# A change to a kernel

A Trainium2 kernel in raw Bass. Each change is traced through the code before it is run; then its result is given, and at the end why.

## The inputs

From the reference program:

~~~python
D_MODEL = 1024
BATCH = 1
SEQ = 512
DEPTH = 1
ATT_PATTERNS = ((128, 1), (512, 4), (2048, 16))
ATT_GROUPS = len(ATT_PATTERNS)
ATT_HEADS = 8
ATT_HEAD_DIM = 64
ATT_WIDTH = ATT_HEADS * ATT_HEAD_DIM
ATT_BLOCK = 128
RWKV_WIDTH = D_MODEL
RWKV_HEAD_DIM = 64
RWKV_HEADS = RWKV_WIDTH // RWKV_HEAD_DIM
DECAY_LORA = 64
AAA_LORA = 64
GATE_LORA = 160
D_FF = 2816
CONV_WIDTH = 3
N_BRANCHES = 2
ATT_IN = ATT_GROUPS * 3 * ATT_WIDTH
RWKV_IN = 3 * RWKV_WIDTH + DECAY_LORA + AAA_LORA + GATE_LORA
GATE_IN = N_BRANCHES * D_MODEL
N_IN = ATT_IN + RWKV_IN + GATE_IN
RMS_EPS = 1e-6
GN_EPS = 64e-5
CHUNK = 64
Q_BLOCK = 128
MLA_HEADS = 8
MLA_NOPE = 64
MLA_ROPE = 32
MLA_QK = MLA_NOPE + MLA_ROPE
MLA_V = 64
Q_LORA = 256
KV_LORA = 128
ROPE_BASE = 10000.0
CA_HEADS = 8
CA_HEAD_DIM = 64
LEFT_CHUNKS = 8
BAND = (LEFT_CHUNKS + 1) * CHUNK
MAX_REL = 256
MLA_WIDTH = MLA_HEADS * MLA_V
CA_WIDTH = CA_HEADS * CA_HEAD_DIM
N_GROUPS = 4
EXPERTS_PER_GROUP = 8
TOP_K = 2
EXPERT_FF = 256
def setup_inputs(seed=0):
    out = dict(first_inputs(seed))
    for name, value in second_inputs(seed + 1).items():
        if name != "x":
            out[name + "_2"] = value
    return out
def setup_inputs(seed=0):
    import zlib
    import numpy as np
    out = dict(_drawn_inputs(seed))
    spreads = {}
    factors = {'norm1_w': 2.967,
     'b_gate': 4.536,
     'w2': 7.34,
     'a0': 4.233,
     'k_k': 4.53,
     'k_a': 3.9,
     'lnx_w': 4.505,
     'lnx_b': 7.19,
     'conv_b': 3.769,
     'g_mix_2': 4.79,
     'g_q_2': 8.0,
     'g_kv_2': 8.0,
     'b_rg_2': 18.691,
     'b_re_2': 17.972,
     'g_final_2': 7.793,
     'g_ffn_2': 5.404}
    for name, (base, spread) in spreads.items():
        noise = np.random.default_rng([zlib.crc32(name.encode()), seed]).standard_normal(out[name].shape)
        drawn = base * np.exp(spread * noise) if base else spread * noise
        out[name] = __import__('jax').numpy.asarray(drawn.astype(out[name].dtype))
    for name, factor in factors.items():
        out[name] = (out[name] * factor).astype(out[name].dtype)
    return out
~~~

## The kernel

This version passes the check below. Parts that the changes do not touch are left out, as marked.

~~~python
from contextlib import ExitStack
import numpy as np
import concourse.bass as bass
from concourse import mybir
F32 = mybir.dt.float32
F32R = mybir.dt.float32r
I32 = mybir.dt.int32
ACT = mybir.ActivationFunctionType
ALU = mybir.AluOpType
AX = mybir.AxisListType
P = 128
T = 512
D = 1024
KT = D // P
R = 4
SLOT = 2048
# ... lines 17 to 70 left out
PHASES = [("ada1", 3), ("lora", 2), ("rkv", 12), ("rw_out", 8), ("qk", 12), ("v", 6), ("at_gate", 4), ("at_out", 4), ("w_o", 4),
          ("up", 22), ("down", 12), ("in2", 9), ("lat2", 14), ("mla_out", 8), ("band_out", 8),
          ("w_out2", 4), ("moe", 96)]
FIRST, _n = {}, 0
for _name, _k in PHASES:
    FIRST[_name] = _n
# ... lines 77 to 81 left out
GATE_BANKS, OUT_BANKS = (1, 3), (0, 2, 4, 5)
PRODUCTS = [("lora", "A"), ("ssq", "A"), ("bonus", "D"), ("tv", "A"), ("tat", "A"), ("tbh", "A"), ("tkh", "A"),
# ... lines 84 to 101 left out
        self.eng, self.sem, self.n, self.off = eng, sem, 0, 0
# ... lines 103 to 108 left out
def build(nc, a, stop=99):
    with ExitStack() as ctx:
        offset_of = {}
        def sb(name, shape, dt=F32):
            offset_of[name] = -(-nc.sbuf_base // 32) * 32
            return ctx.enter_context(nc.sbuf_tensor(name, shape, dt))
        def sem(name):
            return ctx.enter_context(nc.semaphore(name))
        ring = sb("ring", [P, R, SLOT])
# ... lines 118 to 122 left out
        arena = sb("arena", [P, 37888])
        ps = ctx.enter_context(nc.psum_tensor("ps", [P, 8, 512], F32))
        def area(at, *dims):
            n = int(np.prod(dims))
            v = arena[:, at:at + n]
# ... lines 128 to 141 left out
        FIRST_ON_PE = FIRST["lora"]
        FIRST_W = [area(i * SLOT, KT, 256) for i in range(8 - FIRST_ON_PE)]
        FIRST_SUM = area(10240, 8 - FIRST_ON_PE, 256)
        RT, Y0 = area(0, 8, T), area(4096, 8, T)
# ... lines 146 to 157 left out
        VT = area(12288, 4, 1536)
        masks = area(18432, 1792)
        near, every4, every16 = masks[:, 0:256], masks[:, 256:768], masks[:, 768:1280]
        xT = area(0, KT, T)
        cvt = [[area(16384 + (s * 2 + i) * T, T) for i in range(2)] for s in range(2)]
        sil = area(18432, 2, T)
        def rounded(name, at, *shape):
            return nc.alloc_sbuf_tensor_at(name, [P, *shape], F32R, offset=at)
        H_HIGH = rounded("h_high", offset_of["arena"] + 19456 * 4, KT, T)
        H1_HIGH = rounded("h1_high", offset_of["arena"] + 24320 * 4, KT, T)
# ... lines 168 to 173 stand in the diff
        W_LOW = rounded("w_low", offset_of["ring"], R, SLOT)
        QL, KV = area(4096, 2, T), area(5120, T)
        KR, KRS = area(5632, T), area(6144, T)
        QA, KA = area(6656, 8, T), area(10752, 8, T)
        VA = area(14848, 4, T)
        QB, KB, VB = area(16896, 4, T), area(18944, 4, T), area(20992, 4, T)
        BT = area(23040, 8, T)
        CH = area(27136, T)
        COS, SIN = area(27648, T), area(28160, T)
        PROB2 = [[area(28672 + (2 * i + e) * T, T) for e in range(2)] for i in range(2)]
# ... lines 184 to 192 left out
        OUT_W_HIGH = ([rounded(f"w_small_{i}", offset_of["arena"] + (13824 + i * 1024) * 4, SLOT // 2)[:, :] for i in range(2)]
                      + [rounded(f"w_large_{i}", offset_of["arena"] + (16896 + i * SLOT) * 4, SLOT)[:, :] for i in range(2)])
        OA_HIGH = [rounded(f"oa_high_{k}", offset_of["arena"] + at * 4, T)[:, :] for k, at in enumerate((12800, 13312, 15872, 16384))]
        OA_LOW = rounded("oa_low", offset_of["arena"] + 31232 * 4, 4, T)
        OB_HIGH, OB_LOW = [rounded("ob_" + n, offset_of["arena"] + at * 4, 4, T) for n, at in (("high", 25088), ("low", 33280))]
        H3_HIGH = rounded("h3_high", offset_of["arena"] + 20992 * 4, KT, T)
        M2_HIGH, M2_LOW = [rounded("merged2_" + n, offset_of["arena"] + at * 4, KT, T) for n, at in (("high", 27136), ("low", 6656))]
# ... lines 200 to 204 left out
        def out_weight(i):
            m = FIRST["mla_out"] + 4 + i
            size = SLOT // 2 if i < 4 or (i < 12 and i % 2 == 1) else SLOT
            high = OUT_W_HIGH[i % 2 + (2 if i >= 4 else 0)]
            return m, high[:, 0:size], ring[:, m % R, 0:size], W_LOW[:, m % R, 0:size]
        H4_HIGH, H4_LOW = [rounded("h4_" + n, offset_of["arena"] + at * 4, KT, T) for n, at in (("high", 6656), ("low", 10752))]
        IN2_W_HIGH = [rounded(f"in2_w_high_{i}", offset_of["arena"] + at * 4, SLOT)[:, :] for i, at in enumerate((14848, 28672))]
        def in2_weight(i):
            m = FIRST["in2"] + i
            size = SLOT // 2 if i == 2 else SLOT
            return m, IN2_W_HIGH[i % 2][:, 0:size], ring[:, m % R, 0:size], W_LOW[:, m % R, 0:size]
        H2T = area(4096, 4, D)
        H2_HIGH = rounded("h2_high", offset_of["hT"], 4, D)
        H2_LOW = rounded("h2_low", offset_of["arena"] + 4096 * 4, 4, D)
        PICKS = rounded("picks", offset_of["arena"] + 10240 * 4, 2, 4, 2 * SLOTS)
# ... lines 220 to 232 left out
        SEL, F1, F2 = [area(15136 + 128 * i_, 4, 32) for i_ in range(3)]
# ... lines 234 to 236 left out
        WGT, ROW0, RANK2, RANK_IN, WGT_IN = [area(15804 + 8 * i_, 8) for i_ in range(5)]
        GY, GX = area(16384, 8, D), area(24576, 4, D)
        EXPERT_W = [ring[:, (FIRST["moe"] + i) % R, :] for i in range(R)] + [area(28672 + i * SLOT, SLOT) for i in range(2)]
        SECOND_W = [area(at + i * SLOT, SLOT) for at, count in ((16384, 4), (32768, 2)) for i in range(count)]
# ... lines 241 to 248 left out
        full = [sem(f"full{i}") for i in range(R)]
        half_done = sem("half_done")
        freed = {"A": sem("freed_by_act"), "D": sem("freed_by_dve")}
        act_link, dve_link, pool_link = sem("act_link"), sem("dve_link"), sem("pool_link")
        got_const, got_x, got_lora, got_g2, got_masks, got_x1 = [sem(n) for n in (
            "got_const", "got_x", "got_lora", "got_g2", "got_masks", "got_x1")]
        squared, summed, rooted, normed = sem("squared"), sem("summed"), sem("rooted"), sem("normed")
        first_full = [sem(f"first_block_loaded_{i}") for i in range(8 - FIRST_ON_PE)]
        first_summed, first_columned, first_scaled = sem("first_summed"), sem("first_columns_made"), sem("first_scaled")
        consts_made, columned = sem("consts_made"), sem("columns_made")
        ada_full, ada_used = [sem("ada_even_loaded"), sem("ada_odd_loaded")], sem("ada_used")
        scaled = sem("scaled")
        logged = sem("logarithm_made")
        lora_ready = sem("lora_ready")
        made = sem("made")
        emptA, emptD = sem("emptied_by_act"), sem("emptied_by_dve")
        chan, cum, decay, maskp = sem("chan_ready"), sem("cum_ready"), sem("decay_ready"), sem("masked_by_pool")
        stepped, state_ready = sem("stepped"), sem("state_ready")
# ... lines 267 to 272 stand in the diff
        gate_ready, lat_gate = sem("gate_ready"), sem("latent_gate_ready")
        scored, masked, peaked, probbed, turned, turnedS, weighed, outed, diag_made = [sem(n) for n in (
            "scored", "masked", "peaked", "probbed", "turned", "turned_copied", "weighed", "outed", "diagonal_made")]
        squares_added = sem("squares_added")
        ADDED_AT = {1: 0, 2: KT - 1, 4: 2 * (KT - 1)}
        norm_scaled, norm_applied = sem("norm_scaled"), sem("norm_applied")
        SCALED_AT, APPLIED_AT = {1: 0, 3: 8, 4: 16}, {1: 0, 2: 8, 3: 16, 4: 24}
        h_high, w_high, w_low = [sem(n) for n in ("h_high_made", "weights_high_made", "weights_low_made")]
        h1_high, h1_low, w_split, w1_high = [sem(n) for n in ("h1_high_made", "h1_low_made", "weights_split", "weights_cast")]
        convd, silud, hidd = sem("conv_scaled"), sem("silu_ready"), sem("hidden_ready")
        silu_c, got_bias, got_pos, got_router = sem("silu_c"), sem("got_bias"), sem("got_positions"), sem("got_router")
# ... lines 284 to 302 left out
        HALVES = {"lora": (0, 3), "rkv": (0, 24), "rw_out": (8, 8), "qk": (12, 12), "v": (6, 6),
# ... lines 304 to 306 left out
        BEFORE, na, nd = {}, 0, 0
        for ph, _k in PHASES:
            BEFORE[ph] = {"A": na, "D": nd}
            x_, y_ = HALVES.get(ph, (0, 0))
            na, nd = na + x_, nd + y_
        def full_value(m):
            up0, up1 = FIRST["up"], FIRST["up"] + 22
            ups = sum(1 for x in range(up0, min(m, up1 - 1) + 1) if x % R == m % R)
            return 16 * (m // R + 1 + ups)
        def drain_psum(pe, phase):
            for e in "AD":
                if BEFORE[phase][e]:
                    pe.wait_ge(freed[e], BEFORE[phase][e])
# ... lines 320 to 363 left out
        for parts_ in (parts1, parts_mla, parts_band):
            for i_, u_ in enumerate(pairs):
                TURNED.append(TURNED[-1] + 2 * -(-parts_(u_, i_)["tiles"] // 4))
                SCORED.append(SCORED[-1] + len(parts_(u_, i_)["scores"]))
        block = ctx.enter_context(nc.Block())
        @block.sync
        def _(sp):
# ... lines 371 to 374 left out
            def load(src, parts=P):
# ... lines 376 to 380 left out
                dst = ring[0:parts, m % R, 0:size].rearrange("p (k c) -> p k c", c=src.shape[2])
                sp.dma_start(dst, src).then_inc(full[m % R], 16)
# ... lines 383 to 392 left out
            sp.dma_start(W2A2[0:64, :], a["w2"]).then_inc(got_lora, 16)
            sp.dma_start(W2A2[64:128, :], a["a2"]).then_inc(got_lora, 16)
# ... lines 395 to 426 left out
            for i, c0 in enumerate(AFTER):
                load_ada(20 + i)
                load(wcols(a["w_in"], c0))
                if i == 3:
                    sp.wait_ge(half_done, 2 * FIRST["qk"])
# ... lines 432 to 443 left out
            def up_load(m, j):
                for g in range(2):
                    dst = ring[:, m % R, :].rearrange("p (g k c) -> p g k c", g=2, c=P)[:, g]
                    sp.dma_start(dst, upv[:, g, :, j]).then_inc(full[m % R], 8 * 2)
# ... lines 448 to 523 left out
        def _(pe):
            n = [0]
            def slot():
                m = n[0]
                n[0] += 1
                pe.wait_ge(full[m % R], full_value(m))
                return m
            def half(m, hf, bank, rhs, width=P, kts=KT, out=None, start=True, stop=True, inc=1, cols_=256, slot_=None):
                w = ring[:, m % R, 0:kts * cols_].rearrange("p (k c) -> p k c", c=cols_)
                dst = ps[0:width, bank, :] if out is None else out
                for k in range(kts):
                    mm = pe.matmul(dst, w[:, k, hf * P:hf * P + width], rhs(k),
                                   start=(start and k == 0), stop=(stop and k == kts - 1))
                mm.then_inc(half_done, inc)
            def wait_bank(phase, hh, who):
                cnt = who(hh)
# ... lines 540 to 554 left out
            def first_columns(j):
                m = slot()
                w = ring[:, m % R, :].rearrange("p (k c) -> p k c", c=256)
# ... lines 558 to 577 left out
            def h_(k):
                return hT[:, k, :]
            def h_applied(k):
                pe.wait_ge(normed, k + 1)
                return hT[:, k, :]
            if stop < 1:
                return
            drain_psum(pe, "lora")
            m = slot()
            half(m, 0, 0, h_applied)
# ... lines 588 to 593 stand in the diff
                made_n[0] += 1
                assert PNAMES[(i // 2) % len(PRODUCTS)] == name and i % 2 == s
                idx = (i // 2) % len(PRODUCTS)
                held = [(q, PNAMES[idx - 2])] if idx >= 2 else [(q, PNAMES[0])] if idx else [(q - 1, PNAMES[-1]), (q - 1, PNAMES[-2])]
                for pq, pn in held:
                    for e, sm in (("A", emptA), ("D", emptD)):
                        if pq >= 0 and e in PRODUCTS[PNAMES.index(pn)][1]:
                            pe.wait_ge(sm, emptied(pq, pn, s, e))
                for d in dep:
                    for e, sm in (("A", emptA), ("D", emptD)):
                        if e in PRODUCTS[PNAMES.index(d)][1]:
                            pe.wait_ge(sm, emptied(q, d, s, e))
                b = product_bank(name, s)
                last = body(b, 9 + 4 * s - b)
                last.then_inc(made, 1)
            def per_chunk(bank, terms):
                for c in range(NCH):
                    cc = slice(c * C, c * C + C)
                    for i, (l, x) in enumerate(terms):
                        for e in range(2):
                            r = slice(e * 64, e * 64 + 64)
                            mm = pe.matmul(ps[r, bank, cc], l[r, cc], x[r, 0:64] if x is eye64 else x[r, cc],
# ... lines 616 to 640 stand in the diff
                    pe.wait_ge(chan, 6 * q + 1 + s)
                    product(q, "ssq", s, lambda A, B: pe.matmul(ps[:, A, :], headones, tmp[s][10], start=True, stop=True))
                projected(m, 1, 3)
                m = slot()
                projected(m, 0, 4)
                projected(m, 1, 5)
                for s in range(2):
                    pe.wait_ge(chan, 6 * q + 3 + s)
                    product(q, "bonus", s, lambda A, B: pe.matmul(ps[:, A, :], headones, tmp[s][10], start=True, stop=True))
                pe.wait_ge(freed["D"], BEFORE["rkv"]["D"] + 6 * q + 6)
# ... lines 651 to 663 left out
                for li, b in enumerate(LEVELS):
# ... lines 665 to 701 left out
            drain_psum(pe, "rw_out")
            gate_at, gate_slot = [0], [0]
            def gate_matmuls(count):
                for g in range(gate_at[0], min(gate_at[0] + count, 64)):
                    i, k = divmod(g, KT)
                    if k == 0 and i % 2 == 0:
                        gate_slot[0] = slot()
                    if k == 0 and i >= 2:
                        pe.wait_ge(freed["A"], BEFORE["rw_out"]["A"] + i - 1)
                    w = ring[:, gate_slot[0] % R, :].rearrange("p (k c) -> p k c", c=256)
# ... lines 712 to 730 left out
            def y_state(j):
# ... lines 732 to 738 left out
                mm.then_inc(y_made, 1)
            def y_mean(j):
# ... lines 741 to 743 left out
                pe.matmul(ps[:, 0, :], headones, Y0[:, j, :], start=True, stop=True).then_inc(mean_made, 1)
# ... lines 745 to 749 left out
            def y_gate(j):
                b = 5 + 2 * (j % 2)
                if j >= 2:
                    pe.wait_ge(y_final, j - 1)
# ... lines 754 to 772 left out
            pe.wait_ge(y_final, 8)
            def out_slot(i):
                slot()
# ... lines 776 to 778 left out
            def out_half(w, hf, bank, pieces, first_piece):
                wl, wh = w
                n_ = len(pieces)
                for k, (_, high, low) in enumerate(pieces):
                    pe.wait_ge(piece_low, first_piece + k + 1)
                    for i_, (w_, x_) in enumerate(((wl, high), (wh, low), (wh, high))):
                        mm = pe.matmul(ps[:, bank, :], w_[:, k, hf * P:hf * P + P], x_,
                                       start=(k == 0 and i_ == 0), stop=(k == n_ - 1 and i_ == 2))
                mm.then_inc(half_done, 1)
            for g in range(4):
                m = slot()
                for hf in range(2):
# ... lines 791 to 797 stand in the diff
            def alternate(phase, hh):
                if hh >= 4:
                    e = "AD"[hh % 2]
                    pe.wait_ge(freed[e], BEFORE[phase][e] + (hh - 4) // 2 + 1)
            def split_slot():
                m = slot()
                pe.wait_ge(w_split, m - FIRST["qk"] + 1)
                return [v.rearrange("p (k c) -> p k c", c=256) for v in (W_LOW[:, m % R, :], W1_HIGH[:, m % 2, :])]
            def split_half(wl, wh, hf, bank):
                for k in range(KT):
                    for i_, (w_, x_) in enumerate(((wl, H1_HIGH), (wh, H_LOW), (wh, H1_HIGH))):
                        mm = pe.matmul(ps[:, bank, :], w_[:, k, hf * P:hf * P + P], x_[:, k, :],
                                       start=(k == 0 and i_ == 0), stop=(k == KT - 1 and i_ == 2))
                mm.then_inc(half_done, 1)
            drain_psum(pe, "qk")
            pe.wait_ge(h1_low, KT)
            for t in range(12):
                wl, wh = split_slot()
                for hf in range(2):
                    alternate("qk", 2 * t + hf)
                    split_half(wl, wh, hf, (2 * t + hf) % 4)
                columns_of(22 + t)
            def token_major(phase, count):
                drain_psum(pe, phase)
                for t in range(count):
                    wl, wh = split_slot()
                    for hf in range(2):
                        hh = 2 * t + hf
                        alternate(phase, hh)
                        for tt in range(2):
                            tok = (2 * hf + tt) * P
                            for k in range(KT):
                                for i_, (w_, x_) in enumerate(((wh, H_LOW), (wl, H1_HIGH), (wh, H1_HIGH))):
                                    mm = pe.matmul(ps[:, hh % 4, tt * 256:tt * 256 + 256], x_[:, k, tok:tok + P],
                                                   w_[:, k, :], start=(k == 0 and i_ == 0), stop=(k == KT - 1 and i_ == 2))
# ... lines 833 to 835 left out
            drain_psum(pe, "at_gate")
            for g in range(4):
                wl, wh = split_slot()
                for hf in range(2):
# ... lines 840 to 842 left out
                    split_half(wl, wh, hf, i % 4)
                if g < 2:
                    columns_of(40 + g)
            drain_psum(pe, "at_out")
            lat_at, lat_slot = [0], [0]
            def lat_gate_matmuls(count):
                for g in range(lat_at[0], lat_at[0] + count):
                    i, k = divmod(g, KT)
                    if k == 0 and i % 2 == 0:
                        lat_slot[0] = slot()
                    if k == 0 and i >= 1:
                        pe.wait_ge(freed["A"], BEFORE["mla_out"]["A"] + i)
                    w = ring[:, lat_slot[0] % R, :].rearrange("p (k c) -> p k c", c=256)
# ... lines 856 to 860 left out
            def attend(u0, parts_of, prob, probT, gates_beside=0):
                def scores(i):
                    pt = parts_of(pairs[i], i)
                    for x, (e, g, q_, k_, out, at, mask) in enumerate(pt["scores"]):
# ... lines 865 to 910 left out
            for g in range(4):
                m = slot()
                for hf in range(2):
# ... lines 914 to 916 left out
                    half(m, hf, i % 4, lambda k: OT1[k], kts=4)
            if stop < 4:
                return
            drain_psum(pe, "w_o")
            for t in range(4):
                m = slot()
                for hf in range(2):
                    hh = 2 * t + hf
                    if hh >= 4:
                        pe.wait_ge(freed["D"], BEFORE["w_o"]["D"] + hh - 3)
                    half(m, hf, hh % 4, lambda k: merged[:, k, :])
            norm_total(1)
            drain_psum(pe, "up")
            first = n[0]
            def up_slot(m, fv, hbase):
                pe.wait_ge(w_low, fv)
                for g in range(2):
                    wl, wh = [v.rearrange("p (g k c) -> p g k c", g=2, c=P)[:, g]
                              for v in (W_LOW[:, m % R, :], W_HIGH[:, (m - first) % 2, :])]
                    if hbase is not None:
                        pe.wait_ge(freed["D"], hbase + g)
                    for k in range(KT):
                        if m == first and g == 0:
                            applied(1, k)
                        for i_, (w_, x_) in enumerate(((wl, H_HIGH), (wh, H_LOW), (wh, H_HIGH))):
                            mm = pe.matmul(ps[:, (2 * (m - first) + g) % 4, :], w_[:, k, :], x_[:, k, :],
                                           start=(k == 0 and i_ == 0), stop=(k == KT - 1 and i_ == 2))
# ... lines 944 to 953 left out
            drain_psum(pe, "down")
            for mm_ in range(4):
                for part, kts in enumerate((8, 8, 6)):
                    m = n[0]
                    n[0] += 1
                    d = m - FIRST["down"]
                    pe.wait_ge(w_low, 22 + d + 1)
                    wl, wh = [v[:, 0:kts * 256].rearrange("p (k c) -> p k c", c=256) for v in (W_LOW[:, m % R, :], W_HIGH[:, d % 2, :])]
                    for hf in range(2):
                        hh = 2 * mm_ + hf
                        if hh >= 4 and part == 0:
                            pe.wait_ge(freed["D"], BEFORE["down"]["D"] + hh - 3)
                        for k in range(kts):
                            kt = part * 8 + k
                            x_low = HID_LOW[0][:, kt, :] if kt < 2 else HID_LOW[1][:, kt - 2, :]
                            for i_, (w_, x_) in enumerate(((wl, HID_HIGH[:, kt, :]), (wh, x_low), (wh, HID_HIGH[:, kt, :]))):
                                mm = pe.matmul(ps[:, hh % 4, :], w_[:, k, hf * P:hf * P + P], x_,
                                               start=(kt == 0 and i_ == 0), stop=(kt == FT - 1 and i_ == 2))
# ... lines 972 to 976 left out
            drain_psum(pe, "in2")
            def in2_slot(i):
                slot()
# ... lines 980 to 983 left out
            for t in range(7):
                wl, wh = in2_slot(t)
                for hf in range(1 if t == 2 else 2):
                    alternate("in2", o)
                    for k in range(KT):
                        if o == 0:
                            applied(3, k)
                        for i_, (w_, x_) in enumerate(((wl, H4_HIGH), (wh, H4_LOW), (wh, H4_HIGH))):
                            mm = pe.matmul(ps[:, o % 4, :], w_[:, k, hf * P:hf * P + P], x_[:, k, :],
                                           start=(k == 0 and i_ == 0), stop=(k == KT - 1 and i_ == 2))
                    mm.then_inc(half_done, 2 if t == 2 else 1)
                    o += 1
            for t in range(7, 9):
                wl, wh = in2_slot(t)
                for hf in range(2):
                    alternate("in2", o)
                    for tt in range(2):
                        tok = (2 * hf + tt) * P
                        for k in range(KT):
                            for i_, (w_, x_) in enumerate(((wh, H4_LOW), (wl, H4_HIGH), (wh, H4_HIGH))):
                                mm = pe.matmul(ps[:, o % 4, tt * 256:tt * 256 + 256], x_[:, k, tok:tok + P], w_[:, k, :],
                                               start=(k == 0 and i_ == 0), stop=(k == KT - 1 and i_ == 2))
                    mm.then_inc(half_done, 1)
                    o += 1
            def token_slots(phase, o, count, src, kts):
                for t in range(count):
                    m = slot()
                    w = ring[:, m % R, 0:kts * 256].rearrange("p (k c) -> p k c", c=256)
# ... lines 1012 to 1025 left out
            drain_psum(pe, "lat2")
            o = 0
            for h in range(8):
                m = slot()
                for hf in range(2):
                    alternate("lat2", o)
                    half(m, hf, o % 4, lambda k: QL[:, k, :], width=96, kts=2)
                    o += 1
            for t in range(4):
                m = slot()
                for hf in range(2):
                    alternate("lat2", o)
                    w = ring[:, m % R, 0:P]
# ... lines 1039 to 1041 left out
            drain_psum(pe, "mla_out")
# ... lines 1043 to 1053 left out
            drain_psum(pe, "band_out")
# ... lines 1055 to 1067 left out
            drain_psum(pe, "w_out2")
            for t in range(4):
                w = out_slot(12 + t)
                for hf in range(2):
                    hh = 2 * t + hf
                    if hh >= 4:
                        pe.wait_ge(freed["D"], BEFORE["w_out2"]["D"] + hh - 3)
                    out_half(w, hf, hh % 4, M2_PIECES, PIECE_AT["M2"])
# ... lines 1076 to 1106 left out
            def gather(value, par, hf):
                pe.wait_ge(placed, value)
                for tt in range(4):
                    for i_, x_ in enumerate((H2_LOW, H2_HIGH)):
                        mm = pe.matmul(ps[:, hf, :], PICKS[:, par, tt, :], x_[:, tt, hf * 512:hf * 512 + 512],
                                       start=(tt == 0 and i_ == 0), stop=(tt == 3 and i_ == 1))
# ... lines 1113 to 1172 left out
        def _(act):
# ... lines 1174 to 1197 left out
            act.wait_ge(got_lora, 32)
            for i, (dst, rows) in enumerate(((LOW, P), (GLO, P), (GLO2, 32))):
                act.wait_ge(half_done, 2 * FIRST["lora"] + (1, 2, 4)[i])
                act.activation(dst[0:rows], ps[0:rows, i, :], ACT.Identity,
                               scale=OMU[0:rows, 24 + i:25 + i], bias=ZERO[0:rows]).then_inc(scaled, 1)
            act.wait_ge(freed["D"], BEFORE["lora"]["D"] + 1)
            act.activation(LOW[0:64], LOW[0:64], ACT.Tanh).then_inc(act_link, 1)
            act.wait_ge(freed["D"], BEFORE["lora"]["D"] + 3)
# ... lines 1206 to 1208 left out
            act.activation(ZSINK, ZERO, ACT.Copy).then_inc(lora_ready, 1)
# ... lines 1210 to 1212 left out
            def empty_copied(q, name, s, dst):
                made_wait(q, name, s)
                act.activation(dst, ps[:, product_bank(name, s), :], ACT.Copy).then_inc(emptA, 1)
            for q in range(4):
# ... lines 1217 to 1219 left out
                for s in range(2):
                    j = 2 * q + s
                    made_wait(q, "lora", s)
# ... lines 1223 to 1225 left out
                def scale_own(i):
                    part, hf = STREAMED[i // 2], i % 2
                    act.wait_ge(half_done, 2 * FIRST["rkv"] + q * 6 + i + 1)
# ... lines 1229 to 1257 left out
                for s in range(2):
                    empty_copied(q, "y0", s, Y0[:, 2 * q + s, :])
                for s in range(2):
                    j = 2 * q + s
                    made_wait(q, "h", s)
                    act.activation(ST[:, :, j, :], chunks(ps[:, product_bank("h", s), :]), ACT.Copy).then_inc(emptA, 1)
            if stop < 2:
                return
            def y_square(j):
                act.wait_ge(centred, j + 1)
                if j >= 2:
                    act.wait_ge(y_root, j - 1)
                act.activation(ytmp[j % 2][0], Y0[:, j, :], ACT.Square).then_inc(y_sq, 1)
            def y_roots(j):
                act.wait_ge(var_made, j + 1)
                if j >= 2:
                    act.wait_ge(y_final, j - 1)
                rs = ytmp[j % 2][1]
                lg.done(act.activation(rs, ps[:, 2, :], ACT.Ln, scale=1.0 / 64, bias=GNC))
                act.activation(rs, rs, ACT.Exp, scale=-0.5, bias=ZERO).then_inc(y_root, 1)
            def gate_copy(i):
# ... lines 1279 to 1284 stand in the diff
            for t in range(9):
                if t in (1, 2, 3, 5, 6, 7):
                    gate_copy(t + 1 if t < 4 else t)
                if t >= 1:
# ... lines 1289 to 1300 stand in the diff
                if i >= 22:
                    return
                act.wait_ge(full[m % R], full_value(m))
                if i >= 2:
                    act.wait_ge(half_done, 2 * (m - 2) + 2)
                act.activation(W1_HIGH[:, m % 2, :], ring[:, m % R, :], ACT.Copy).then_inc(w1_high, 1)
            cast_weights(0)
            cast_weights(1)
            if stop < 3:
                return
            act.wait_ge(freed["D"], BEFORE["qk"]["D"])
            for i in range(12):
                act.wait_ge(half_done, 2 * FIRST["qk"] + 2 * i + 1)
                act.activation(QK[:, 2 * i, :], ps[:, 2 * i % 4, :], ACT.Copy).then_inc(freed["A"], 1)
                cast_weights(i + 2)
            for i in range(6):
                act.wait_ge(half_done, 2 * FIRST["v"] + 2 * i + 1)
                act.activation(VT[:, 0:2, i * 256:i * 256 + 256], ps[:, 2 * i % 4, :].rearrange("p (a b) -> p a b", b=256),
                               ACT.Copy).then_inc(freed["A"], 1)
                cast_weights(i + 14)
            for i in range(8):
                act.wait_ge(half_done, 2 * FIRST["at_gate"] + i + 1)
# ... lines 1323 to 1329 left out
            def lat_gate_copy():
                i = lat_at[0]
                lat_at[0] += 1
                act.wait_ge(half_done, 2 * FIRST["mla_out"] + i + 1)
                act.activation(LAT_GATE[i], ps[:, 4, :], ACT.Copy).then_inc(freed["A"], 1)
            def out_weight_high(i):
# ... lines 1336 to 1338 left out
                act.wait_ge(full[m % R], full_value(m))
                if i >= 2:
                    act.wait_ge(half_done, 2 * (m - 2) + 2)
                act.activation(high, full_, ACT.Copy).then_inc(out_w_high, 1)
            def high_piece(piece):
                act.activation(piece[1], piece[0], ACT.Copy).then_inc(piece_high, 1)
            def attend(u0, parts_of, prob, probT, gates_beside=False, split_beside=False):
# ... lines 1346 to 1352 left out
                def copies(i, e):
# ... lines 1354 to 1357 left out
                    for t_ in range(0, n_, 4):
# ... lines 1359 to 1362 left out
                        act.activation(probT[i % 2][e][:, t_ * P:(t_ + k) * P], ps[:, 5 + g % 2, 0:k * P],
                                       ACT.Copy).then_inc(turnedS, 1)
# ... lines 1365 to 1381 left out
            up_first = FIRST["up"]
            def weights_high(j, i=0):
                m = up_first + j
                act.wait_ge(full[m % R], full_value(m) + 32 * i)
                act.activation(W_HIGH[:, j % 2, :], ring[:, m % R, :], ACT.Copy).then_inc(w_high, 1)
            def down_weights_high(d):
                m = FIRST["down"] + d
                size = (2048, 2048, 1536)[d % 3]
                act.wait_ge(full[m % R], full_value(m))
                act.wait_ge(half_done, 2 * (m - 2) + 2)
                act.activation(W_HIGH[:, d % 2, 0:size], ring[:, m % R, 0:size], ACT.Copy).then_inc(w_high, 1)
# ... lines 1393 to 1398 left out
            for k in range(KT + 1):
# ... lines 1400 to 1403 left out
                if k >= 1:
                    act.wait_ge(logged, h_value[k - 1])
                    act.activation(H_HIGH[:, k - 1, :], hT[:, k - 1, :], ACT.Copy).then_inc(h_high, 1)
            act.wait_ge(norm_applied, APPLIED_AT[1] + KT)
            H0 = 2 * FIRST["up"]
# ... lines 1409 to 1449 left out
            def in2_weight_high(i):
# ... lines 1451 to 1453 left out
                act.wait_ge(full[m % R], full_value(m))
                if i >= 2:
                    act.wait_ge(half_done, 2 * (m - 2) + 2)
                act.activation(high, full_, ACT.Copy).then_inc(in2_w_high, 1)
# ... lines 1458 to 1461 left out
            for k in range(KT + 1):
# ... lines 1463 to 1466 left out
                if k >= 1:
                    act.wait_ge(logged, h_value[k - 1])
                    act.activation(H4_HIGH[:, k - 1, :], hT[:, k - 1, :], ACT.Copy).then_inc(h4_high, 1)
            act.wait_ge(angled, 1)
            act.activation(ANG[:, 0:2, :], ANG[:, 0:2, :], ACT.Sin, bias=ZERO).then_inc(rotated, 1)
            def psum_out(phase, o, dst, src, v):
                act.wait_ge(half_done, 2 * FIRST[phase] + v)
                act.activation(dst, src, ACT.Copy).then_inc(freed["A"], 1)
# ... lines 1475 to 1511 left out
            for g in range(4):
                for hf in range(2):
                    i = 2 * g + hf
                    act.wait_ge(half_done, 2 * FIRST["band_out"] + 4 * g + hf + 1)
                    if i >= 2:
                        act.wait_ge(freed["D"], BEFORE["band_out"]["D"] + i - 1)
                    elif i == 0:
# ... lines 1519 to 1538 left out
            for g in range(8):
                act.wait_ge(h2_made, g + 1)
                act.activation(H2T[:, g // 2, g % 2 * 512:g % 2 * 512 + 512], ps[:, 4 + g % 2, :], ACT.Copy).then_inc(h2_ready, 1)
            act.wait_ge(h2_ready, 8)
            for hf in range(2):
                for tt in range(4):
                    act.activation(H2_HIGH[:, tt, hf * 512:hf * 512 + 512], H2T[:, tt, hf * 512:hf * 512 + 512],
                                   ACT.Copy).then_inc(h2_high, 1)
            act.activation(SINK[:, 0:1], ZERO, ACT.Copy).then_inc(copied["A"], 1)
            for b in range(2):
                act.activation(SINK[:, 2 + b:3 + b], ZERO, ACT.Copy).then_inc(y_stored[b], 16)
# ... lines 1550 to 1552 left out
            def copy_tokens(value, hf):
                act.wait_ge(gathered, value)
                act.activation(TOK[:, hf, :], ps[:, hf, :], ACT.Copy).then_inc(tok_copied, 1)
            def tokens(value, par, hf):
                act.wait_ge(tok_turned, value)
                act.activation(XE[:, par, 4 * hf:4 * hf + 4].rearrange("p k s -> p (k s)"), ps[:, TOK_BANK[hf], :],
                               ACT.Copy).then_inc(xe_ready, 1)
# ... lines 1560 to 1563 left out
            with act.Fori(0, rounds) as r:
                with act.Fori(0, 8) as i:
                    for j in range(2):
# ... lines 1567 to 1575 left out
                        act.activation(YO[:, j, 0:512], ps[:, 4, :], ACT.Copy).then_inc(copied["A"], 1)
# ... lines 1577 to 1585 left out
        def _(pool):
# ... lines 1587 to 1589 left out
            for q in range(4):
                for li, b in enumerate(LEVELS):
# ... lines 1592 to 1599 left out
            def weights_low(j, value):
                pool.wait_ge(w_high, value)
                slot_ = (FIRST["up"] + j) % R
                pool.tensor_tensor(W_LOW[:, slot_, :], ring[:, slot_, :], W_HIGH[:, j % 2, :].bitcast(F32), ALU.subtract).then_inc(w_low, 1)
# ... lines 1604 to 1608 left out
            for d in range(12):
                slot_, size = (FIRST["down"] + d) % R, (2048, 2048, 1536)[d % 3]
                pool.wait_ge(w_high, 22 + d + 1)
                pool.tensor_tensor(W_LOW[:, slot_, 0:size], ring[:, slot_, 0:size], W_HIGH[:, d % 2, 0:size].bitcast(F32),
                                   ALU.subtract).then_inc(w_low, 1)
            if stop < 5:
                return
            pool.wait_ge(half_done, 2 * FIRST["in2"])
# ... lines 1617 to 1628 left out
            pool.wait_ge(half_done, 2 * FIRST["w_out2"])
# ... lines 1630 to 1647 left out
        def _(dve):
# ... lines 1649 to 1684 left out
            for i, w in enumerate(FIRST_W):
# ... lines 1686 to 1706 left out
            for i, (dst, rows) in enumerate(((LOW, P), (GLO, P), (GLO2, 32))):
# ... lines 1708 to 1717 left out
            for q in range(4):
# ... lines 1719 to 1721 left out
                def complete(i):
                    dve.wait_ge(freed["D"], BEFORE["rkv"]["D"] + 6 * q + i)
                for s in range(2):
                    t_ = tmp[s]
                    dve.wait_ge(emptA, emptied(q, "lora", s, "A"))
                    lk.done(dve.tensor_tensor_scan(t_[5], cst("restart"), t_[3], 0.0, ALU.mult, ALU.add))
                    tt(t_[6], t_[5], t_[3], ALU.subtract).then_inc(cum, 1)
# ... lines 1729 to 1763 left out
                for name, d, mask in (("ab", 2, "pair1"), ("abT", 11, "upper"), ("akT", 11, "upper"),
                                      ("rbT", 12, "upto"), ("rkT", 13, "upto")):
                    for s in range(2):
# ... lines 1767 to 1771 left out
                        elif name == "abT":
# ... lines 1773 to 1799 left out
            def y_add(j):
                dve.wait_ge(y_made, j + 1)
                tt(Y0[:, j, C:T], ps[:, 4, C:T], Y0[:, j, C:T], ALU.add).then_inc(y_added, 1)
            def y_centre(j):
                dve.wait_ge(mean_made, j + 1)
                stt(Y0[:, j, :], ps[:, 0, :], -1.0 / 64, Y0[:, j, :], ALU.mult, ALU.add).then_inc(centred, 1)
            def y_finish(j):
                dve.wait_ge(y_root, j + 1)
                rs = ytmp[j % 2][1]
                y = Y0[:, j, :]
                lk.done(stt(y, y, col("lnx_w", j), rs, ALU.mult, ALU.mult))
# ... lines 1811 to 1819 stand in the diff
                if 0 <= t - 1 < 8:
                    y_centre(t - 1)
                ada_rest(2 * t + 1)
            def low_weights(i):
                m = FIRST["qk"] + i
                if i >= 22:
                    return
                dve.wait_ge(w1_high, i + 1)
                tt(W_LOW[:, m % R, :], ring[:, m % R, :], W1_HIGH[:, m % 2, :].bitcast(F32), ALU.subtract).then_inc(w_split, 1)
            for i in range(8):
                dve.wait_ge(half_done, 2 * FIRST["rw_out"] + 8 + i + 1)
                dve.wait_ge(gate_ready, i + 1)
                tt(merged[:, i, :], ps[:, OUT_BANKS[i % 4], :], merged[:, i, :], ALU.mult).then_inc(freed["D"], 1)
# ... lines 1833 to 1838 stand in the diff
                if i % 2 == 1:
                    ada_rest(20 + i // 2)
            if stop < 3:
                return
            dve.wait_ge(freed["A"], BEFORE["qk"]["A"])
            for i in range(12):
                dve.wait_ge(half_done, 2 * FIRST["qk"] + 2 * i + 2)
                dve.tensor_copy(QK[:, 2 * i + 1, :], ps[:, (2 * i + 1) % 4, :]).then_inc(freed["D"], 1)
                low_weights(i + 2)
                ada_rest(24 + i)
            for i in range(6):
                dve.wait_ge(half_done, 2 * FIRST["v"] + 2 * i + 2)
# ... lines 1851 to 1859 left out
            def out_weight_low(i):
# ... lines 1861 to 1864 left out
                tt(low, full_, high.bitcast(F32), ALU.subtract).then_inc(out_w_low, 1)
            pieces_n = [0]
            def low_piece(piece):
                pieces_n[0] += 1
                dve.wait_ge(piece_high, pieces_n[0])
                tt(piece[2], piece[0], piece[1].bitcast(F32), ALU.subtract).then_inc(piece_low, 1)
            def attend(u0, parts_of, prob, OT, split_beside=False):
                def peaks(i):
# ... lines 1873 to 1876 left out
                    for x, (e, g, _, _, out, at, mask) in enumerate(pt["scores"]):
# ... lines 1878 to 1911 left out
            for i in range(8):
                dve.wait_ge(half_done, 2 * FIRST["at_out"] + i + 1)
# ... lines 1914 to 1923 left out
            def residual(phase, gates, k_norm, last_weight=None):
                for i in range(8):
                    if phase == "down":
                        dve.wait_ge(half_done, 2 * FIRST[phase] + 6 * (i // 2) + 4 + i % 2 + 1)
                    else:
                        dve.wait_ge(half_done, 2 * FIRST[phase] + i + 1)
# ... lines 1930 to 1939 left out
            for k in range(KT + 2):
                if k < KT:
                    tt(hT[:, k, :], xT[:, k, :], RSTD, ALU.mult).then_inc(norm_scaled, 1)
                if k >= 2:
                    dve.wait_ge(h_high, k - 1)
                    tt(H_LOW[:, k - 2, :], hT[:, k - 2, :], H_HIGH[:, k - 2, :].bitcast(F32),
                       ALU.subtract).then_inc(norm_applied, 1)
            D0, H0 = BEFORE["up"]["D"], 2 * FIRST["up"]
            def up_slot(jj, cb, lbase):
# ... lines 1949 to 1966 left out
                tt(low, val, high.bitcast(F32), ALU.subtract).then_inc(hidd, 1)
# ... lines 1968 to 1985 left out
            def in2_weight_low(i):
                _, high, full_, low = in2_weight(i)
                dve.wait_ge(in2_w_high, i + 1)
                tt(low, full_, high.bitcast(F32), ALU.subtract).then_inc(in2_w_low, 1)
# ... lines 1990 to 1992 left out
            for k in range(KT + 2):
                if k < KT:
                    tt(hT[:, k, :], xT[:, k, :], RSTD, ALU.mult).then_inc(norm_scaled, 1)
                if k >= 2:
                    dve.wait_ge(h4_high, k - 1)
                    tt(H4_LOW[:, k - 2, :], hT[:, k - 2, :], H4_HIGH[:, k - 2, :].bitcast(F32),
                       ALU.subtract).then_inc(norm_applied, 1)
# ... lines 2000 to 2007 left out
            for i_, quarter in enumerate((0.0, 0.25)):
                o_, tr = ANG[:, i_, :], ANG[:, 3, :]
# ... lines 2010 to 2016 left out
                if i_ == 0:
# ... lines 2018 to 2025 left out
            def psum_out(phase, dst, src, v):
                dve.wait_ge(half_done, 2 * FIRST[phase] + v)
                dve.tensor_copy(dst, src).then_inc(freed["D"], 1)
# ... lines 2029 to 2053 left out
            for h in range(8):
                dve.wait_ge(half_done, 2 * FIRST["lat2"] + 2 * h + 2)
# ... lines 2056 to 2068 left out
            for g in range(4):
                for k in range(2 * g, 2 * g + 2):
                    low_piece(H3_PIECES[k])
                for i in range(2 * g, 2 * g + 2):
                    dve.wait_ge(half_done, 2 * FIRST["mla_out"] + 8 + i + 1)
# ... lines 2074 to 2079 left out
            for g in range(4):
# ... lines 2081 to 2083 left out
                for i in range(2 * g, 2 * g + 2):
                    dve.wait_ge(half_done, 2 * FIRST["band_out"] + 4 * g + 2 + i % 2 + 1)
# ... lines 2086 to 2103 left out
            red = lambda o_, i_, op: lk.done(dve.tensor_reduce(o_, i_, AX.X, op))
# ... lines 2105 to 2126 left out
            lk.done(tt(ex[:, :, 0:4], LG, bc(GM, 4), ALU.subtract))
            tt(ex[:, :, 4], M2, M1, ALU.subtract).then_inc(route_exp, 1)
# ... lines 2129 to 2142 left out
            def low_tokens(hf):
                for tt_ in range(4):
                    dve.wait_ge(h2_high, 4 * hf + tt_ + 1)
                    tt(H2_LOW[:, tt_, hf * 512:hf * 512 + 512], H2T[:, tt_, hf * 512:hf * 512 + 512],
                       H2_HIGH[:, tt_, hf * 512:hf * 512 + 512].bitcast(F32), ALU.subtract).then_inc(h2_low, 1)
# ... lines 2148 to 2170 left out
            for w, F_ in enumerate((F1, F2)):
# ... lines 2172 to 2203 left out
                        dve.tensor_copy(YO[:, j, 512:D], ps[:, 5, :]).then_inc(copied["D"], 1)
# ... lines 2205 to 2267 left out
~~~

## The check

Each version is built for the chip and then run in the instruction-level simulator with its race detector on. The run must end, and the outputs must be finite and agree with the reference within bounds. A version can fail by a data race, a semaphore race, a deadlock, NaN or inf, wrong values, a read of memory that it has not written, or a refusal by the build. The simulator fills memory that was never written with NaN and refuses most reads of bytes that still belong to an earlier tile.

## Change 1, to the kernel above

~~~diff
--- before.py
+++ after.py
@@ -168,6 +168,9 @@
         W1_HIGH = rounded("w1_high", offset_of["arena"] + 20224 * 4, 2, SLOT)
         H_LOW = rounded("h_low", offset_of["hT"], KT, T)
         W_HIGH = rounded("w_high", offset_of["arena"] + 23552 * 4, 2, SLOT)
+        RWO_HIGH = rounded("rwkv_out_high", offset_of["arena"], 2, SLOT)
+        Y0_HIGH = rounded("y_high", offset_of["arena"] + 8192 * 4, KT, T)
+        Y0_LOW = rounded("y_low", offset_of["arena"] + 4096 * 4, KT, T)
         HID_HIGH = rounded("hid_high", offset_of["arena"] + 4096 * 4, FT, T)
         HID_LOW = (rounded("hid_low_first", offset_of["arena"] + 15360 * 4, 2, T),
                    rounded("hid_low_rest", offset_of["arena"] + 27648 * 4, FT - 2, T))
@@ -267,6 +270,7 @@
         y_made, mean_made, var_made, g_made = sem("y_made"), sem("mean_made"), sem("var_made"), sem("g_made")
         y_added, centred, y_sq, y_root, y_final = [sem(n) for n in (
             "y_added", "centred", "y_squared", "y_rooted", "y_final")]
+        rwo_high, rwo_low, y_high, y_low = [sem(n) for n in ("rwkv_out_high_made", "rwkv_out_low_made", "y_high_made", "y_low_made")]
         out_w_high, out_w_low, piece_high, piece_low = [sem(n) for n in (
             "out_weights_high", "out_weights_low", "piece_high_made", "piece_low_made")]
         in2_w_high, in2_w_low, h4_high = [sem(n) for n in ("in2_weights_high", "in2_weights_low", "h4_high_made")]
@@ -588,6 +592,8 @@
             half(m, 1, 1, h_)
             m = slot()
             half(m, 0, 2, h_, width=32, cols_=32, inc=2)
+            pe.wait_ge(lora_ready, 1)
+            pe.wait_ge(got_lora, 32)
             made_n = [0]
             def product(q, name, s, body, dep=()):
                 i = made_n[0]
@@ -616,25 +622,22 @@
                                            start=(i == 0), stop=(i == len(terms) - 1))
                 return mm
             for q in range(4):
-                def projected(m, hf, i):
-                    hh = q * 6 + i
-                    if hh >= 4:
-                        pe.wait_ge(freed["D"], BEFORE["rkv"]["D"] + hh - 3)
-                    elif hh < 3:
-                        pe.wait_ge(freed["D"], BEFORE["lora"]["D"] + hh + 1)
-                    half(m, hf, hh % 4, h_)
-                m = slot()
-                projected(m, 0, 0)
-                projected(m, 1, 1)
                 if q == 0:
-                    pe.wait_ge(lora_ready, 1)
-                    pe.wait_ge(got_lora, 32)
+                    drain_psum(pe, "rkv")
                 for s in range(2):
                     j = 2 * q + s
                     def lora(A, B, j=j):
                         pe.matmul(ps[:, A, :], W2A2[0:64, j * P:j * P + P], LOW[0:64, :], start=True, stop=True)
                         return pe.matmul(ps[:, B, :], W2A2[64:128, j * P:j * P + P], LOW[64:128, :], start=True, stop=True)
                     product(q, "lora", s, lora)
+                def projected(m, hf, i):
+                    hh = q * 6 + i
+                    if hh >= 4:
+                        pe.wait_ge(freed["D"], BEFORE["rkv"]["D"] + hh - 3)
+                    half(m, hf, hh % 4, h_)
+                m = slot()
+                projected(m, 0, 0)
+                projected(m, 1, 1)
                 m = slot()
                 projected(m, 0, 2)
                 for s in range(2):
@@ -791,7 +794,16 @@
                     i = 2 * g + hf
                     if i >= 4:
                         pe.wait_ge(freed["D"], BEFORE["rw_out"]["D"] + i - 3)
-                    half(m, hf, OUT_BANKS[i % 4], lambda k: Y0[:, k, :])
+                    if hf == 0:
+                        pe.wait_ge(rwo_low, g + 1)
+                        wl, wh = [v.rearrange("p (k c) -> p k c", c=256) for v in (W_LOW[:, m % R, :], RWO_HIGH[:, g % 2, :])]
+                    for k in range(KT):
+                        if i == 0:
+                            pe.wait_ge(y_low, k + 1)
+                        for i_, (w_, x_) in enumerate(((wl, Y0_HIGH), (wh, Y0_LOW), (wh, Y0_HIGH))):
+                            mm = pe.matmul(ps[:, OUT_BANKS[i % 4], :], w_[:, k, hf * P:hf * P + P], x_[:, k, :],
+                                           start=(k == 0 and i_ == 0), stop=(k == KT - 1 and i_ == 2))
+                    mm.then_inc(half_done, 1)
                 columns_of(18 + g)
             if stop < 3:
                 return
@@ -1279,6 +1291,17 @@
                 act.wait_ge(half_done, 2 * FIRST["rw_out"] + i + 1)
                 act.activation(merged[:, i, :], ps[:, GATE_BANKS[i % 2], :], ACT.Identity,
                                bias=col("b_gate", 8 + i)).then_inc(freed["A"], 1)
+            def y_cast(j):
+                act.wait_ge(y_final, j + 1)
+                act.activation(Y0_HIGH[:, j, :], Y0[:, j, :], ACT.Copy).then_inc(y_high, 1)
+            def rwo_cast(g):
+                m = FIRST["rw_out"] + 4 + g
+                act.wait_ge(full[m % R], full_value(m))
+                if g < 2:
+                    act.wait_ge(y_made, 8)
+                else:
+                    act.wait_ge(half_done, 2 * (m - 2) + 2)
+                act.activation(RWO_HIGH[:, g % 2, :], ring[:, m % R, :], ACT.Copy).then_inc(rwo_high, 1)
             act.wait_ge(emptD, 4 * PER_QUAD["D"])
             gate_copy(0)
             gate_copy(1)
@@ -1289,12 +1312,19 @@
                     y_roots(t - 1)
                 if t < 8:
                     y_square(t)
-            act.wait_ge(y_final, 8)
+                if t >= 3:
+                    y_cast(t - 3)
+            rwo_cast(0)
+            y_cast(6)
+            y_cast(7)
+            rwo_cast(1)
             act.activation(C2S, col("c_2", 0, 8), ACT.Silu).then_inc(silu_c, 1)
             act.wait_ge(freed["A"], BEFORE["rw_out"]["A"] + 8)
             for i in range(8):
                 act.activation(merged[:, i, :], merged[:, i, :], ACT.Sigmoid).then_inc(gate_ready, 1)
             for k in range(KT):
+                if k % 4 == 0:
+                    rwo_cast(2 + k // 4)
                 act.activation(H1_HIGH[:, k, :], hT[:, k, :], ACT.Copy).then_inc(h1_high, 1)
             def cast_weights(i):
                 m = FIRST["qk"] + i
@@ -1811,9 +1841,23 @@
                 lk.done(stt(y, y, col("lnx_b", j), BON[:, j, :], ALU.add, ALU.add))
                 dve.wait_ge(g_made, j + 1)
                 tt(y, ps[:, 5 + 2 * (j % 2), :], y, ALU.mult).then_inc(y_final, 1)
+            def y_rest(j):
+                dve.wait_ge(y_high, j + 1)
+                tt(Y0_LOW[:, j, :], Y0[:, j, :], Y0_HIGH[:, j, :].bitcast(F32), ALU.subtract).then_inc(y_low, 1)
+            def rwo_rest(g):
+                m = FIRST["rw_out"] + 4 + g
+                dve.wait_ge(rwo_high, g + 1)
+                tt(W_LOW[:, m % R, :], ring[:, m % R, :], RWO_HIGH[:, g % 2, :].bitcast(F32), ALU.subtract).then_inc(rwo_low, 1)
             for t in range(10):
                 if 0 <= t - 2 < 8:
                     y_finish(t - 2)
+                if t >= 4:
+                    y_rest(t - 4)
+                if t == 9:
+                    rwo_rest(0)
+                    y_rest(6)
+                    y_rest(7)
+                    rwo_rest(1)
                 ada_rest(2 * t)
                 if t < 8:
                     y_add(t)
@@ -1833,6 +1877,8 @@
                 for k in range(2 * i - 4, 2 * i - 2) if 2 <= i < 6 else ():
                     dve.wait_ge(h1_high, k + 1)
                     tt(H_LOW[:, k, :], hT[:, k, :], H1_HIGH[:, k, :].bitcast(F32), ALU.subtract).then_inc(h1_low, 1)
+                if i in (1, 3):
+                    rwo_rest(2 + i // 2)
                 if i == 5:
                     low_weights(0)
                     low_weights(1)
~~~

### Trace

1. Hunks in order.
 - Aliases: `RWO_HIGH` (arena 0..4096), `Y0_HIGH` (8192..12288), `Y0_LOW` (4096..8192, the bytes of `Y0`).
 - Four semaphores: `rwo_high, rwo_low, y_high, y_low`.
 - PE: the waits for `lora_ready` and `got_lora` move to the end of the lora phase. The "lora" products move ahead of `projected(m, 0, 0)`, and `drain_psum(pe, "rkv")` replaces the per-half waits on lora banks.
 - PE: the RWKV output product becomes three matmuls per k over `W_LOW`, `RWO_HIGH`, `Y0_HIGH`, `Y0_LOW`.
 - ACT: `y_cast` and `rwo_cast` are defined, then placed in and after the `t` loop and in the `H1_HIGH` loop.
 - DVE: `y_rest` and `rwo_rest` are defined, then placed in its `t` loop and in the loop over `merged`.

2. Slot numbers. ada1 takes 0-2, lora 3-4, rkv 5-16, rw_out 17-24. The four output weights are m = 21..24, so `m % R` = 1, 2, 3, 0. `W_LOW` is placed at `offset_of["ring"]`, so `rwo_rest` subtracts in place, element on element, after `dve.wait_ge(rwo_high, g + 1)`. The cast read the slot first, under `act.wait_ge(full[m % R], full_value(m))`. PE reads only after `pe.wait_ge(rwo_low, g + 1)`. Sound.

3. `RWO_HIGH` covers arena 0..4096, which is `RT, Y0 = area(0, 8, T), area(4096, 8, T)`, so it lies on RT. Is RT still read when it is overwritten? `rwo_cast(0)` waits `y_made` at 8, and `y_state` increments `y_made` from its own last matmul, which the Trainium skill's tensor engine page supports as an in-order completion. The body of `y_state` is left out, but that is the apparent guard. For g = 2 the wait is `2 * 21 + 2` = 44, the second half of slot 21, the former user of parity 0. For g = 3 it is 46, slot 22. Both match.

4. The moved lora products. `held` in `product` uses the order of PNAMES, which is unchanged: "lora" is still first in each q and still i = 2·15-like steps apart by the same `made_n`. Banks obey `b, 9 + 4 * s - b`: the pair sums to 9 or 13, while `projected` uses `hh % 4`, banks 0-3. At q = 0, `drain_psum(pe, "rkv")` waits D = 3 (HALVES gives lora (0, 3)), which covers all three lora banks that the removed `elif hh < 3` branch guarded. Could the wait for `lora_ready` hang? ACT's chain to it uses `half_done` of lora and `freed["D"]` of lora, at counts up to +3, none of which needs an rkv half in the printed lines. For q ≥ 1, the emptying of the last products of q - 1 precedes ACT's `made_wait(q, "lora", s)`, and needs no projection of q. No cycle is visible.

5. Operands. `Y0_HIGH` and the other aliases are F32R, and each matmul pairs F32R with F32R. DVE reads the high halves through `.bitcast(F32)`. The lhs/rhs shapes are [128, 128] and [128, 512], into one 2 KiB bank. The flags run start at k = 0, i_ = 0 and stop at k = 7, i_ = 2. Legal. The owner of arena 8192..12288 in this phase stands in left-out lines, so that overlap is not decided here.

6. Now the waits of the two `t` loops, by hand. The ACT loop body, in order, is `gate_copy`, `y_roots(t - 1)`, `y_square(t)`, and then the new `if t >= 3: y_cast(t - 3)`. `y_square(j)` begins with `act.wait_ge(centred, j + 1)`. The DVE loop body, in order and apart from the new `if t == 9:` block, is `y_finish(t - 2)`, the new `if t >= 4: y_rest(t - 4)`, `ada_rest(2 * t)`, `y_add(t)`, `y_centre(t - 1)`, `ada_rest(2 * t + 1)`. `y_centre` gives the one increment of `centred`.

 - DVE t = 1: `y_centre(0)`, centred = 1.
 - DVE t = 2: `y_finish(0)`, which waits `y_root` 1, supplied by ACT t = 1. Then y_final = 1, and `y_centre(1)` gives centred = 2.
 - ACT t = 1: `y_square(1)` waits centred 2. It is met.
 - DVE t = 3: `y_finish(1)` waits `y_root` 2, from ACT t = 2's `y_roots(1)`. Then `y_centre(2)` gives centred = 3.
 - ACT t = 2: `y_square(2)` waits centred 3. It is met.
 - DVE t = 4: `y_finish(2)` waits `y_root` 3, from ACT t = 3's `y_roots(2)`, which precedes `y_square(3)`. It is met.

7. Does the next pair of waits close? DVE t = 4 continues with `y_rest(0)`: `dve.wait_ge(y_high, 1)`. The first `y_high` increment is `y_cast(0)`, in ACT t = 3, placed after `y_square(3)`. `y_square(3)` waits `act.wait_ge(centred, 4)`. The fourth `centred` increment is `y_centre(3)`, issued in DVE t = 4 by `if 0 <= t - 1 < 8: y_centre(t - 1)`, below `y_rest(0)` in the same trip.

 So DVE waits for `y_high` 1, held behind ACT's wait for `centred` 4, held behind DVE's wait. Is there any other supplier? `y_high` is created by this change and only `y_cast` increments it; every call of `y_cast` stands at or after that point on ACT. At DVE t = 4, `centred` stands at 3, from trips 1, 2 and 3. Both engines execute their streams in order (the Trainium skill's tensor engine page gives ACT and DVE as strict FIFO), so neither can step past its wait. The cycle closes on every schedule.

8. PE in this state. Its `y_mean` and variance products for later heads need `centred` or `y_sq` steps that never come, so it stops as well, and it cannot free either engine: neither wait names a PE semaphore. SP's loads do not increment `y_high` or `centred`.

9. The rest, briefly. At the end of the loops the order is consistent: ACT runs `rwo_cast(0)`, `y_cast(6)`, `y_cast(7)`, `rwo_cast(1)` after its loop, and DVE runs `rwo_rest(0)`, `y_rest(6)`, `y_rest(7)`, `rwo_rest(1)` in trip t = 9 of its loop, behind `y_finish(7)`. `rwo_rest(2)` at i = 1 of the `merged` loop needs `rwo_high` 3, hence `half_done` 44, which PE reaches from `rwo_low` 1 and `y_low` 8. At i = 3, `rwo_rest(3)` needs `half_done` 46, reached after slot 22, whose half i = 4 needs `freed["D"]` +1, already given by i = 0, and i + 1 likewise by `merged` trip 1. But i = 5 (slot 22's hf 1 is i = 3; slot 23 starts at i = 4) shifts this: slot 22 covers i = 2 and 3 and needs no `freed["D"]` at all. No second hang appears there.

10. Weighing. The lora reorder and the weight split hold up in the printed lines. The overlap of `Y0_HIGH` with unseen buffers is only possible. The crossed waits between `y_rest(0)` and `y_square(3)` are certain: the first trip that contains `y_rest` cannot complete. The forecast is a deadlock early in the rw_out phase, with DVE at `y_high` ≥ 1 and ACT at `centred` ≥ 4.

Verdict before the run: it deadlocks (chance of passing: 3 in 100).

### Result

The version deadlocked.

~~~text
DeadlockException: Deadlock detected!
simulate(): machine quiescent with 8 timeline(s) still parked — deadlock:
  Core 0: DVE waits for ACT, ACT waits for DVE.
  The program has branches, so an instruction said to be still to come may never run.
  Core 0: DVE is stuck at I-15582 (TensorTensor, kernel.py:1846): y_high_made (Sem156) is 0 and must be >= 1. ACT I-12893 (Activation, kernel.py:1296) would add 1, but comes 2 instructions after I-12890, where ACT is stuck; 7 more instructions would add to it.
  Core 0: ACT is stuck at I-12890 (EventSemaphore, just before kernel.py:1282): centred (Sem150) is 3 and must be >= 4. DVE I-15604 (TensorScalarPtr, kernel.py:1835) would add 1, but comes 12 instructions after I-15582, where DVE is stuck; 4 more instructions would add to it.
  Core 0: SP is stuck at I-165 (DMACopy, kernel.py:405): ada_used (Sem132) is 10 and must be >= 11. DVE I-15591 (TensorScalarPtr, kernel.py:1696) would add 1, but comes 5 instructions after I-15582, where DVE is stuck; 69 more instructions would add to it.
  Core 0: PL is stuck at I-14521 (TensorTensor, kernel.py:1633): weights_high_made (Sem180) is 0 and must be >= 1. ACT I-13328 (Activation, kernel.py:1416) would add 1, but comes 272 instructions after I-12890, where ACT is stuck; 21 more instructions would add to it.
  Core 0: PE is stuck at I-5959 (EventSemaphore, just before kernel.py:752): y_squared (Sem151) is 3 and must be >= 4. ACT I-12891 (Activation, kernel.py:1282) would add 1, but comes 1 instruction 
~~~

## Trying a fix

Step 7 found this. DVE stops in `y_rest(0)` on `y_high_made` 0 of 1; ACT stops before `y_square(3)` on `centred` 3 of 4. A repair must let `y_cast(t - 3)` precede `y_square(t)`; swapping them on ACT leaves the order of DVE's last trip intact.

~~~diff
--- before.py
+++ after.py
@@ -1311,8 +1311,8 @@
                 if t >= 1:
                     y_roots(t - 1)
+                if t >= 3:
+                    y_cast(t - 3)
                 if t < 8:
                     y_square(t)
-                if t >= 3:
-                    y_cast(t - 3)
             rwo_cast(0)
             y_cast(6)
~~~

`y_cast(t - 3)` needs `y_final` at t - 2, from DVE trip t - 1, whereas `y_square(t)` already needs `y_centre(t)` from trip t + 1, so the swap adds no later dependence. DVE's `y_rest(t - 4)` then needs only the cast behind `y_roots(t - 2)`, which `y_finish(t - 2)` has awaited. No count changes. The remaining risk is a second fault in the split: the left-out owners of arena 8192 to 12288 and the last readers of RT. Passing is more likely than not. Chance of passing: 73 in 100.

The patched version passed the check.

The run confirms the order on ACT; the patched version was not run on a chip. The swap cures the fault. It drops no hunk of the change and adds no wait, but `y_square(t)` now queues behind `y_cast(t - 3)` and its wait for `y_final`. The try's "A repair must let `y_cast(t - 3)` precede `y_square(t)`" is too strong: in DVE trips 4 to 8, `y_rest(t - 4)` could instead stand below `y_centre(t - 1)` (not run). The moved "lora" products passed with the rest, and no run tested them alone.

## Why change 1 failed

The rule is in-order issue: an engine's later increment cannot pass its own earlier wait. The code shows the waits, and the Trainium skill's tensor engine page calls the ACT and DVE queues strict FIFO. Before the change, the printed lines of DVE's loop waited for ACT only at `y_root` in `y_finish` (the body of `ada_rest` is left out), which `y_roots` supplies ahead of `y_square` in its trip. A chip would hang too (not run).

The trace in hindsight. Steps 6 and 7 decided it, and the message confirms both values.

Unsupported: step 4's "i = 2·15-like steps" has no printed ground; the code takes the position in a q from `(i // 2) % len(PRODUCTS)`, and that length is not printed. False: step 9's "needs `freed["D"]` +1, already given by i = 0" is attached to slot 22, which holds i = 2 and 3 and needs none; the step corrects that itself.

Step 3 rested on the left-out body of `y_state`, step 4 partly on unprinted waits, step 5 on unprinted owners of arena 8192 to 12288. The patched version keeps all three, so the check accepts them together.

To carry over. When a change adds a cast on one in-order engine and its dependent subtraction on another inside existing paired loops, write out both orders over the trips that wait on each other (here ACT's trip 3 and DVE's trip 4) and check that neither new wait stands ahead of the increment the other engine needs to reach its supplier.
